# Spacing of the differential-attention heads' stages across the weight-streaming units in `window`

A Trainium2 kernel in raw Bass, reviewed for correctness before it was run.

## The reference

~~~python
import math
import jax, jax.numpy as jnp
from jax import lax
import numpy as np
D_MODEL = 2048
BATCH = 1
SEQ = 256
DEPTH = 1
MIX_WIDTH = D_MODEL
DIFF_WIDTH = MIX_WIDTH // 2
MLA_WIDTH = MIX_WIDTH - DIFF_WIDTH
DH_DIFF = 64
DV_DIFF = 2 * DH_DIFF
H_DIFF = DIFF_WIDTH // DV_DIFF
QK_NOPE = 128
QK_ROPE = 64
QK_HEAD = QK_NOPE + QK_ROPE
V_MLA = 128
H_MLA = MLA_WIDTH // V_MLA
Q_LORA = 512
KV_LORA = 256
ROPE_THETA = 10000.0
D_FF = ((8 * D_MODEL + 3 * 256 - 1) // (3 * 256)) * 256
REL_BUCKETS = 32
REL_MAX_DIST = 128
Q_BLOCK = 128
EPS = 1e-6
Q_DIFF_COLS = H_DIFF * 2 * DH_DIFF
K_DIFF_COLS = H_DIFF * 2 * DH_DIFF
V_DIFF_COLS = H_DIFF * DV_DIFF
IN_COLS = Q_DIFF_COLS + K_DIFF_COLS + V_DIFF_COLS + Q_LORA + KV_LORA + QK_ROPE
def rms_norm(x, g):
    xf = x.astype(jnp.float32)
    y = xf * lax.rsqrt(jnp.mean(xf * xf, axis=-1, keepdims=True) + EPS)
    return (y * g.astype(jnp.float32)).astype(x.dtype)
def t5_bucket(rel):
    nb = REL_BUCKETS // 2
    max_exact = nb // 2
    base = jnp.where(rel > 0, nb, 0)
    n = jnp.abs(rel)
    nf = jnp.maximum(n, 1).astype(jnp.float32)
    large = max_exact + (jnp.log(nf / max_exact) / math.log(REL_MAX_DIST / max_exact)
                         * (nb - max_exact)).astype(jnp.int32)
    large = jnp.minimum(large, nb - 1)
    return base + jnp.where(n < max_exact, n, large)
def rope_tables(seq):
    pos = jnp.arange(seq, dtype=jnp.float32)
    inv = 1.0 / (ROPE_THETA ** (jnp.arange(0, QK_ROPE, 2, dtype=jnp.float32) / QK_ROPE))
    ang = pos[:, None] * inv[None, :]
    return jnp.cos(ang)[:, None, :], jnp.sin(ang)[:, None, :]
def rope_tail(x, cos, sin):
    nope, pe = x[..., :QK_NOPE], x[..., QK_NOPE:]
    half = QK_ROPE // 2
    x1, x2 = pe[..., :half], pe[..., half:]
    c, s = cos.astype(x.dtype), sin.astype(x.dtype)
    return jnp.concatenate([nope, x1 * c - x2 * s, x2 * c + x1 * s], axis=-1)
def to_blocks(t):
    b, s = t.shape[:2]
    return jnp.moveaxis(t.reshape(b, s // Q_BLOCK, Q_BLOCK, *t.shape[2:]), 1, 0)
def from_blocks(t):
    t = jnp.moveaxis(t, 0, 1)
    return t.reshape(t.shape[0], t.shape[1] * t.shape[2], *t.shape[3:])
def differential_attention(q, k, v, lam, rel_bias):
    s = q.shape[1]
    scale = DH_DIFF ** -0.5
    k_pos = jnp.arange(s, dtype=jnp.int32)
    lam32 = lam.astype(jnp.float32)
    def block(args):
        q_blk, i = args
        logits = jnp.einsum('bqhcd,bkhcd->bchqk', q_blk, k).astype(jnp.float32) * scale
        q_pos = i * Q_BLOCK + jnp.arange(Q_BLOCK, dtype=jnp.int32)
        bias = rel_bias[t5_bucket(k_pos[None, :] - q_pos[:, None])]
        logits = logits + jnp.transpose(bias, (2, 0, 1)).astype(jnp.float32)
        p = jax.nn.softmax(logits, axis=-1)
        a = (p[:, 0] - lam32 * p[:, 1]).astype(v.dtype)
        return jnp.einsum('bhqk,bkhe->bqhe', a, v)
    out = lax.map(block, (to_blocks(q), jnp.arange(s // Q_BLOCK, dtype=jnp.int32)))
    return from_blocks(out)
def latent_attention(q, k, v):
    scale = QK_HEAD ** -0.5
    def block(q_blk):
        logits = jnp.einsum('bqhd,bkhd->bhqk', q_blk, k).astype(jnp.float32) * scale
        p = jax.nn.softmax(logits, axis=-1).astype(v.dtype)
        return jnp.einsum('bhqk,bkhd->bqhd', p, v)
    return from_blocks(lax.map(block, to_blocks(q)))
def first_inputs(seed: int = 0) -> dict:
    key = jax.random.key(seed)
    ks = jax.random.split(key, 24)
    f32 = jnp.float32
    L = DEPTH
    def w(k, shape, fan_in, scale=1.0):
        return jax.random.normal(k, shape, f32) * (scale * fan_in ** -0.5)
    def gain(k, shape):
        return 1.0 + 0.02 * jax.random.normal(k, shape, f32)
    return {
        "x": jax.random.normal(ks[0], (BATCH, SEQ, D_MODEL), f32),
        "c": jax.random.normal(ks[1], (BATCH, D_MODEL), f32),
        "rel_bias": 0.5 * jax.random.normal(ks[2], (REL_BUCKETS, H_DIFF), f32),
        "w_ada": w(ks[3], (L, D_MODEL, 6 * D_MODEL), D_MODEL, 0.5),
        "b_ada": 0.1 * jax.random.normal(ks[4], (L, 6 * D_MODEL), f32),
        "g_norm1": gain(ks[5], (L, D_MODEL)),
        "w_in": w(ks[6], (L, D_MODEL, IN_COLS), D_MODEL),
        "g_q_diff": gain(ks[7], (L, DH_DIFF)),
        "g_k_diff": gain(ks[8], (L, DH_DIFF)),
        "lambda_vecs": 0.1 * jax.random.normal(ks[9], (L, 4, DH_DIFF), f32),
        "g_subln": gain(ks[10], (L, DV_DIFF)),
        "g_q_a": gain(ks[11], (L, Q_LORA)),
        "w_q_b": w(ks[12], (L, Q_LORA, H_MLA * QK_HEAD), Q_LORA),
        "g_kv_a": gain(ks[13], (L, KV_LORA)),
        "w_kv_b": w(ks[14], (L, KV_LORA, H_MLA * (QK_NOPE + V_MLA)), KV_LORA),
        "g_q_mla": gain(ks[15], (L, QK_HEAD)),
        "g_k_mla": gain(ks[16], (L, QK_HEAD)),
        "w_out": w(ks[17], (L, MIX_WIDTH, D_MODEL), MIX_WIDTH),
        "g_norm2": gain(ks[18], (L, D_MODEL)),
        "w_gate": w(ks[19], (L, D_MODEL, D_FF), D_MODEL),
        "w_up": w(ks[20], (L, D_MODEL, D_FF), D_MODEL),
        "w_down": w(ks[21], (L, D_FF, D_MODEL), D_FF),
    }
def first_block(x, c, rel_bias, w_ada, b_ada, g_norm1, w_in, g_q_diff, g_k_diff, lambda_vecs,
              g_subln, g_q_a, w_q_b, g_kv_a, w_kv_b, g_q_mla, g_k_mla, w_out,
              g_norm2, w_gate, w_up, w_down):
    b, s, _ = x.shape
    cos, sin = rope_tables(s)
    c_act = jax.nn.silu(c)
    for l in range(DEPTH):
        lambda_init = 0.8 - 0.6 * math.exp(-0.3 * l)
        mod = c_act @ w_ada[l] + b_ada[l]
        sh1, sc1, gt1, sh2, sc2, gt2 = [m[:, None, :] for m in jnp.split(mod, 6, axis=-1)]
        h = rms_norm(x, g_norm1[l]) * (1 + sc1) + sh1
        proj = h @ w_in[l]
        o = 0
        q_d = proj[..., o:o + Q_DIFF_COLS].reshape(b, s, H_DIFF, 2, DH_DIFF); o += Q_DIFF_COLS
        k_d = proj[..., o:o + K_DIFF_COLS].reshape(b, s, H_DIFF, 2, DH_DIFF); o += K_DIFF_COLS
        v_d = proj[..., o:o + V_DIFF_COLS].reshape(b, s, H_DIFF, DV_DIFF); o += V_DIFF_COLS
        cq = proj[..., o:o + Q_LORA]; o += Q_LORA
        ckv = proj[..., o:o + KV_LORA]; o += KV_LORA
        k_pe = proj[..., o:o + QK_ROPE]
        lv = lambda_vecs[l]
        lam = (jnp.exp(jnp.sum(lv[0] * lv[1])) - jnp.exp(jnp.sum(lv[2] * lv[3]))
               + lambda_init)
        q_d = rms_norm(q_d, g_q_diff[l])
        k_d = rms_norm(k_d, g_k_diff[l])
        a_out = differential_attention(q_d, k_d, v_d, lam, rel_bias)
        a_out = (rms_norm(a_out, g_subln[l]) * (1.0 - lambda_init)).reshape(b, s, DIFF_WIDTH)
        q_m = (rms_norm(cq, g_q_a[l]) @ w_q_b[l]).reshape(b, s, H_MLA, QK_HEAD)
        kv = (rms_norm(ckv, g_kv_a[l]) @ w_kv_b[l]).reshape(b, s, H_MLA, QK_NOPE + V_MLA)
        k_nope, v_m = kv[..., :QK_NOPE], kv[..., QK_NOPE:]
        k_m = jnp.concatenate(
            [k_nope, jnp.broadcast_to(k_pe[:, :, None, :], (b, s, H_MLA, QK_ROPE))], axis=-1)
        q_m = rope_tail(rms_norm(q_m, g_q_mla[l]), cos, sin)
        k_m = rope_tail(rms_norm(k_m, g_k_mla[l]), cos, sin)
        b_out = latent_attention(q_m, k_m, v_m).reshape(b, s, MLA_WIDTH)
        mix = jnp.concatenate([a_out, b_out], axis=-1) @ w_out[l]
        x = x + gt1 * mix
        h2 = rms_norm(x, g_norm2[l]) * (1 + sc2) + sh2
        ffn = (jax.nn.silu(h2 @ w_gate[l]) * (h2 @ w_up[l])) @ w_down[l]
        x = x + gt2 * ffn
    return x
CONV_WIDTH = D_MODEL // 2
CONV_K = 3
HEAD_DIM = 128
ATTN_WIDTH = D_MODEL // 2
N_HEADS = ATTN_WIDTH // HEAD_DIM
D_FF_2 = 4 * D_MODEL
BLOCK_Q = 128
SPLIT_SIZES = (CONV_WIDTH, CONV_WIDTH, CONV_WIDTH,
               ATTN_WIDTH, ATTN_WIDTH, ATTN_WIDTH,
               N_HEADS, D_MODEL, D_MODEL)
IN_COLS_2 = sum(SPLIT_SIZES)
SPLIT_POINTS = tuple(int(v) for v in np.cumsum(SPLIT_SIZES)[:-1])
def rmsnorm(x, g):
    xf = x.astype(jnp.float32)
    y = xf * lax.rsqrt(jnp.mean(xf * xf, axis=-1, keepdims=True) + EPS)
    return (y * g.astype(jnp.float32)).astype(x.dtype)
def causal_dwconv(u, w):
    s = u.shape[1]
    up = jnp.pad(u, ((0, 0), (CONV_K - 1, 0), (0, 0)))
    y = w[0] * up[:, 0:s, :]
    for j in range(1, CONV_K):
        y = y + w[j] * up[:, j:j + s, :]
    return y
def forgetting_attention(q, k, v, log_f):
    b, s, h, d = q.shape
    nb = s // BLOCK_Q
    c = jnp.cumsum(log_f, axis=1).transpose(0, 2, 1)
    qh = q.transpose(0, 2, 1, 3)
    kh = k.transpose(0, 2, 1, 3)
    vh = v.transpose(0, 2, 1, 3)
    scale = float(d) ** -0.5
    q_blocks = qh.reshape(b, h, nb, BLOCK_Q, d).transpose(2, 0, 1, 3, 4)
    c_blocks = c.reshape(b, h, nb, BLOCK_Q).transpose(2, 0, 1, 3)
    k_pos = jnp.arange(s)
    def one_block(args):
        qb, cb, i = args
        logits = jnp.einsum('bhqd,bhkd->bhqk', qb, kh).astype(jnp.float32) * scale
        logits = logits + cb[..., :, None] - c[..., None, :]
        q_pos = i * BLOCK_Q + jnp.arange(BLOCK_Q)
        causal = k_pos[None, :] <= q_pos[:, None]
        logits = jnp.where(causal, logits, -jnp.inf)
        p = jax.nn.softmax(logits, axis=-1)
        return jnp.einsum('bhqk,bhkd->bhqd', p.astype(vh.dtype), vh)
    out = lax.map(one_block, (q_blocks, c_blocks, jnp.arange(nb)))
    return out.transpose(1, 0, 3, 2, 4).reshape(b, s, h * d)
def second_inputs(seed: int = 0) -> dict:
    key = jax.random.key(seed)
    ks = jax.random.split(key, 14)
    nrm = jax.random.normal
    x = nrm(ks[0], (BATCH, SEQ, D_MODEL), jnp.float32)
    g_mix = 1.0 + 0.02 * nrm(ks[1], (DEPTH, D_MODEL), jnp.float32)
    w_in = nrm(ks[2], (DEPTH, D_MODEL, IN_COLS_2), jnp.float32) * D_MODEL ** -0.5
    b_f = 2.0 + 0.5 * nrm(ks[3], (DEPTH, N_HEADS), jnp.float32)
    b_gate = 0.02 * nrm(ks[4], (DEPTH, 2 * D_MODEL), jnp.float32)
    conv_w = nrm(ks[5], (DEPTH, CONV_K, CONV_WIDTH), jnp.float32) * CONV_K ** -0.5
    w_conv_out = nrm(ks[6], (DEPTH, CONV_WIDTH, D_MODEL), jnp.float32) * CONV_WIDTH ** -0.5
    w_attn_out = nrm(ks[7], (DEPTH, ATTN_WIDTH, D_MODEL), jnp.float32) * ATTN_WIDTH ** -0.5
    w_mix_out = nrm(ks[8], (DEPTH, D_MODEL, D_MODEL), jnp.float32) * D_MODEL ** -0.5
    g_mlp = 1.0 + 0.02 * nrm(ks[9], (DEPTH, D_MODEL), jnp.float32)
    w_ff1 = nrm(ks[10], (DEPTH, D_MODEL, D_FF_2), jnp.float32) * D_MODEL ** -0.5
    w_ff2 = nrm(ks[11], (DEPTH, D_FF_2, D_MODEL), jnp.float32) * D_FF_2 ** -0.5
    g_final = 1.0 + 0.02 * nrm(ks[12], (D_MODEL,), jnp.float32)
    return {"x": x, "g_mix": g_mix, "w_in": w_in, "b_f": b_f, "b_gate": b_gate,
            "conv_w": conv_w, "w_conv_out": w_conv_out, "w_attn_out": w_attn_out,
            "w_mix_out": w_mix_out, "g_mlp": g_mlp, "w_ff1": w_ff1, "w_ff2": w_ff2,
            "g_final": g_final}
def second_block(x, g_mix, w_in, b_f, b_gate, conv_w, w_conv_out, w_attn_out,
              w_mix_out, g_mlp, w_ff1, w_ff2, g_final):
    b, s, _ = x.shape
    for l in range(DEPTH):
        h = rmsnorm(x, g_mix[l])
        z = jnp.einsum('bsd,dc->bsc', h, w_in[l])
        cb, cc, cv, q, k, v, f_logit, gate_c, gate_a = jnp.split(z, SPLIT_POINTS, axis=-1)
        conv_y = cb * causal_dwconv(cc * cv, conv_w[l])
        conv_branch = jnp.einsum('bsc,cd->bsd', conv_y, w_conv_out[l])
        log_f = jax.nn.log_sigmoid(f_logit.astype(jnp.float32) + b_f[l].astype(jnp.float32))
        attn = forgetting_attention(q.reshape(b, s, N_HEADS, HEAD_DIM),
                                    k.reshape(b, s, N_HEADS, HEAD_DIM),
                                    v.reshape(b, s, N_HEADS, HEAD_DIM), log_f)
        attn_branch = jnp.einsum('bsc,cd->bsd', attn, w_attn_out[l])
        gc = jax.nn.sigmoid(gate_c + b_gate[l, :D_MODEL])
        ga = jax.nn.sigmoid(gate_a + b_gate[l, D_MODEL:])
        merged = gc * conv_branch + ga * attn_branch
        x = x + jnp.einsum('bsd,de->bse', merged, w_mix_out[l])
        h = rmsnorm(x, g_mlp[l])
        u = jnp.square(jax.nn.relu(jnp.einsum('bsd,df->bsf', h, w_ff1[l])))
        x = x + jnp.einsum('bsf,fd->bsd', u, w_ff2[l])
    return rmsnorm(x, g_final)
def setup_inputs(seed=0):
    out = dict(first_inputs(seed))
    for name, value in second_inputs(seed + 1).items():
        if name != "x":
            out[name + "_2"] = value
    return out
def reference(
    x, c, rel_bias, w_ada, b_ada, g_norm1, w_in, g_q_diff, g_k_diff, lambda_vecs, g_subln,
    g_q_a, w_q_b, g_kv_a, w_kv_b, g_q_mla, g_k_mla, w_out, g_norm2, w_gate, w_up, w_down,
    g_mix_2, w_in_2, b_f_2, b_gate_2, conv_w_2, w_conv_out_2, w_attn_out_2, w_mix_out_2,
    g_mlp_2, w_ff1_2, w_ff2_2, g_final_2,
):
    x = first_block(
        x, c, rel_bias, w_ada, b_ada, g_norm1, w_in, g_q_diff, g_k_diff, lambda_vecs, g_subln,
        g_q_a, w_q_b, g_kv_a, w_kv_b, g_q_mla, g_k_mla, w_out, g_norm2, w_gate, w_up, w_down,
    )
    return second_block(
        x, g_mix_2, w_in_2, b_f_2, b_gate_2, conv_w_2, w_conv_out_2, w_attn_out_2, w_mix_out_2,
        g_mlp_2, w_ff1_2, w_ff2_2, g_final_2,
    )
_drawn_inputs = setup_inputs
def setup_inputs(seed=0):
    import zlib
    import numpy as np
    out = dict(_drawn_inputs(seed))
    spreads = {}
    factors = {'g_norm1': 8.0,
     'g_q_diff': 8.0,
     'g_k_diff': 8.0,
     'lambda_vecs': 8.0,
     'g_subln': 8.0,
     'g_q_a': 8.0,
     'g_kv_a': 8.0,
     'g_q_mla': 8.0,
     'g_k_mla': 8.0,
     'g_norm2': 6.931,
     'g_mix_2': 3.077,
     'b_gate_2': 8.0,
     'g_mlp_2': 15.387,
     'g_final_2': 7.314,
     'b_f_2': 4.275}
    for name, (base, spread) in spreads.items():
        noise = np.random.default_rng([zlib.crc32(name.encode()), seed]).standard_normal(out[name].shape)
        drawn = base * np.exp(spread * noise) if base else spread * noise
        out[name] = __import__('jax').numpy.asarray(drawn.astype(out[name].dtype))
    for name, factor in factors.items():
        out[name] = (out[name] * factor).astype(out[name].dtype)
    return out
~~~

## The kernel before

This version passed the check below.

Parts that the change does not touch are left out, as marked.

~~~python
import concourse.bass as bass
from concourse import mybir
from contextlib import ExitStack, contextmanager
import math
import numpy as np
F32 = mybir.dt.float32
F32R = mybir.dt.float32r
ACT = mybir.ActivationFunctionType
ALU = mybir.AluOpType
AX = mybir.AxisListType
P = 128
S = 256
TT = S // P
D = 2048
DC = D // P
NW = 512
UC = 2
DU = 2
RAW = 4
SPL = 4
AHEAD = 3
H = 8
EPS = 1e-6
F1 = 5632
F2 = 8192
Q_LORA, KV_LORA, ROPE, NOPE = 512, 256, 64, 128
QKH = NOPE + ROPE
LAM0 = 0.8 - 0.6 * math.exp(0.0)
SC_D = 64 ** -0.5
SC_M = QKH ** -0.5
SC_F = 128 ** -0.5
LAT = 3072
IN2_F = 6144
IN2_G = IN2_F + H
NADA = 6 * D // NW
MASKED = -1e30
# ... lines 37 to 48 left out
KV_PAIR = (0, 1, 2, 1)
C_ID, C_TRI, C_COS, C_SIN, C_MASK, C_END = 0, 128, 256, 320, 384, 512
SEGMENTS = ((0, 8), (8, 4), (12, 4))
LEAD = 2 * SEGMENTS[0][1]
NPRO = 32
PRO_RING = 4
GAPS = [0] * 12 + [2 * ((i + 1) * 24 // 39 - i * 24 // 39) for i in range(38)] + [0] * 3 + [2]
LAST_OUT = 2 * len(GAPS) - 1
ORDER = "".join("w" + "a" * g for g in GAPS)
# ... lines 58 to 60 left out
LOADS_W = [k for k, c in enumerate(ORDER) if c == "w"]
LOADS_A = [k for k, c in enumerate(ORDER) if c == "a"]
assert len(LOADS_A) == 4 * NADA - NPRO
PARTS = ("sh1", "sc1", "gt1", "sh2", "sc2", "gt2")
PROLOGUE = [(kind, k0, n) for k0, n in SEGMENTS for kind in (0, 1)]
GROUPS = PROLOGUE + [(kind, 8 * pair, 8) for kind, pair in ((3, 0), (4, 0), (3, 1), (2, 0), (2, 1), (4, 1))]
LOAD_OF = [(g, r) for g, (kind, k0, n) in enumerate(GROUPS) for r in range(n)]
WIDE = len(LOAD_OF)
# ... lines 69 to 147 left out
def build(nc, A, out, scr_bias, scr_x):
    ctx = ExitStack()
    with ctx:
        def sb(name, shape, dt=F32, c=ctx):
            return c.enter_context(nc.sbuf_tensor(name, shape, dt))
        def sem(name):
            return ctx.enter_context(nc.semaphore(name))
        sb("to_line", [P, 96])
        raw = sb("raw", [P, RAW, DU * UC * NW])
        w_hi = sb("w_hi", [P, SPL, UC * NW], F32R)
        w_lo = sb("w_lo", [P, SPL, UC * NW], F32R)
        with ExitStack() as c1:
            xT = sb("xT", [P, DC, S], F32, c1)
            early_mix = sb("early_mix", [P, 2, DU * UC * NW], F32, c1)
        mixT_hi = sb("mixT_hi", [P, DC, S], F32R)
        mixT_lo = sb("mixT_lo", [P, DC, S], F32R)
        with ExitStack() as c1:
            actT_hi = sb("actT_hi", [P, DC, S], F32R, c1)
            actT_lo = sb("actT_lo", [P, DC, S], F32R, c1)
        with ExitStack() as c1:
            q_nope = sb("q_nope", [P, H, S], F32, c1)
            k_nope = sb("k_nope", [P, H, S], F32, c1)
            q_rope = sb("q_rope", [P, H // 2, S], F32, c1)
            k_rope = sb("k_rope", [P, H // 2, S], F32, c1)
            v_mla = sb("v_mla", [P, TT, H * P], F32, c1)
        sb("stretch", [P, 2 * DC * S])
        x_res = sb("x_res", [P, TT, D])
        v_tok = sb("v_tok", [P, TT, H * P])
        wide = sb("wide", [P, TT, D])
        work = sb("work", [P, 2, TT * NW])
        stg, sq = work[:, 0, :], work[:, 1, :]
        tmp = sb("tmp", [P, 2, 2 * S])
        probs = sb("probs", [P, 4, S])
        att = sb("att", [P, 6 * S])
        attw = att[:, 0:2 * S].rearrange("p (t s) -> p t s", t=TT)
        attT = att[:, 2 * S:4 * S].rearrange("p (t s) -> p t s", t=TT)
        ostg = att[:, 4 * S:5 * S].rearrange("p (t d) -> p t d", t=TT)
        pst = att[:, 5 * S:6 * S].rearrange("p (t d) -> p t d", t=TT)
        cc = att[:, 0:4 * (S + 2)].rearrange("p (k s) -> p k s", k=4)
        cst = sb("cst", [P, C_END])
        cols1 = sb("cols1", [P, P])
        cols2 = sb("cols2", [P, P])
        mcol = sb("mcol", [P, len(PARTS), DC])
        part = sb("part", [P, NW])
        ssx = sb("ssx", [P, TT, D // NW])
        gains = sb("gains", [P, 256])
        gsub, gqr, gkr = gains[:, 0:128], gains[:, 128:192], gains[:, 192:256]
        turns_q = sb("turns_q", [P, 4, TT, ROPE // 2])
        bf = sb("bf", [P, H])
        lam = sb("lam", [P, 1])
        ss = sb("ss", [P, 16])
        rstd = sb("rstd", [P, 2, 16])
        half = sb("half", [P, 16])
        sspe = sb("sspe", [P, TT])
        kpe = sb("kpe", [P, TT, ROPE])
        kr = sb("kr", [P, TT, ROPE])
        rt = sb("rt", [P, 4, P])
        diag = rt[:, 0:TT, :]
        nmx = sb("nmx", [P, 4])
        rs = sb("rs", [P, 4])
        rr = sb("rr", [P, 4])
        ccol = sb("ccol", [P, DC, 32])
        ceff = sb("ceff", [P, TT, H])
        ones = sb("ones", [P, P])
        sel = sb("sel", [P, 2])
        f_raw = sb("f_raw", [P, DC, H])
        f_both = sb("f_both", [P, DC, 2 * H], F32R)
        lf = sb("lf", [P, 6, TT * H])
        cT = sb("cT", [P, S])
        relb = sb("relb", [32, H])
        lsc = sb("lsc", [P, 4])
        rows = tmp[:, 0, :].rearrange("p (a n) -> p a n", a=4)
        lvec = tmp[:, 1, 0:256]
        mirror = att[:, 0:P]
        lprod = tmp[:, 1, 256:384].rearrange("p (a d) -> p a d", a=2)
        hot = v_tok[0:32, 0, 0:512]
        brow = v_tok[0:H, 1, 0:512]
        gains_row = probs[0:1, :, :].rearrange("p a s -> p (a s)")
        gbias = probs[:, :, :].rearrange("p a s -> p (a s)").rearrange("p (g n) -> p g n", g=2)
        ident = cst[:, C_ID:C_ID + P]
        tri = cst[:, C_TRI:C_TRI + P]
        r_mix, r_mix2, r_mlp = kpe[:, 0, 0:TT], kpe[:, 0, TT:2 * TT], kpe[:, 1, 0:TT]
        cos = cst[:, C_COS:C_COS + 64].rearrange("p (t d) -> p t d", t=TT)
        sin = cst[:, C_SIN:C_SIN + 64].rearrange("p (t d) -> p t d", t=TT)
        cmask = cst[:, C_MASK:C_MASK + P]
        early = [early_mix[:, 0, :], early_mix[:, 1, :], wide[:, 0, :], wide[:, 1, :]]
        qT = x_res[:, 0, :].rearrange("p (h s) -> p h s", h=H)
        kT = x_res[:, 1, :].rearrange("p (h s) -> p h s", h=H)
        biasW = wide[:, :, :].rearrange("p t n -> p (t n)")[:, 0:H * 384]
        biasE = biasW.rearrange("p (h m) -> p h m", h=H)
        grow = v_tok[:, :, :].rearrange("p t n -> p (t n)")
        acc = [ctx.enter_context(nc.psum_tensor(f"acc{i}", [P, TT, NW], F32)) for i in range(3)]
        bank = [ctx.enter_context(nc.psum_tensor(f"bank{i}", [P, NW], F32)) for i in range(2)]
        lgt = acc[2][:, :, :].rearrange("p b (t s) -> p (b t) s", t=2)
        lgt2 = acc[2][:, :, 0:S]
        attT3 = att[:, 2 * S:2 * S + 3 * P]
        raw_in = [sem(f"raw_in{i}") for i in range(RAW)]
        early_in = [sem(f"early_in{i}") for i in range(PRO_RING)]
        hi_ready = sem("hi_ready")
        lo_ready = sem("lo_ready")
        unit_used = sem("unit_used")
        kv_summed = sem("kv_summed")
        even_used = sem("even_used")
        acc_free = [sem(f"acc_free{i}") for i in range(3)]
        bank_full = [sem(f"bank_full{i}") for i in range(2)]
        bank_free = [sem(f"bank_free{i}") for i in range(2)]
        bank_hi = sem("bank_hi")
        tmp_ready = sem("tmp_ready")
        tmp_used = sem("tmp_used")
        stg_ready = sem("stg_ready")
        act_ready = sem("act_ready")
        sq_ready = sem("sq_ready")
        ss_ready = sem("ss_ready")
        rstd_ready = sem("rstd_ready")
        rstd_used = sem("rstd_used")
        lgt_full = sem("lgt_full")
        lgt_scaled = sem("lgt_scaled")
        nmx_ready = sem("nmx_ready")
        p_ready = sem("p_ready")
        attw_ready = sem("attw_ready")
        o_ready = sem("o_ready")
        diag_ready = sem("diag_ready")
        ach = sem("ach")
        dch = sem("dch")
        pch = sem("pch")
        rows_in = sem("rows_in")
        cst_in = sem("cst_in")
        hot_in = sem("hot_in")
        gain_in = sem("gain_in")
        x_in = sem("x_in")
        part_ready = sem("part_ready")
        mod_ready = sem("mod_ready")
        brow_ready = sem("brow_ready")
        brow_out = sem("brow_out")
        bias_in = sem("bias_in")
        rows2_in = sem("rows2_in")
        bf_in = sem("bf_in")
        c_ready = sem("c_ready")
        col_ready = sem("col_ready")
        ada_used = sem("ada_used")
        lam_exp = sem("lam_exp")
        xb_in = sem("xb_in")
        gt_in = sem("gt_in")
        gt1_bias = sem("gt1_bias")
        gt2_bias = sem("gt2_bias")
        gt_used = sem("gt_used")
        xg_ready = sem("xg_ready")
        half_summed = sem("half_summed")
        half_ready = sem("half_ready")
        xg_summed = sem("xg_summed")
        x_ready = sem("x_ready")
        x_saved = sem("x_saved")
        gb_in = [sem(f"gb_in{i}") for i in range(2)]
        gb_used = sem("gb_used")
        f_in = sem("f_in")
        f_hi_ready = sem("f_hi_ready")
        f_split = sem("f_split")
        f_full = sem("f_full")
        f_copied = sem("f_copied")
        f_abs = sem("f_abs")
        f_exp = sem("f_exp")
        lf_ready = sem("lf_ready")
        c_taken = sem("c_taken")
        facc_done = sem("facc_done")
        const_set = sem("const_set")
        lam_sum = sem("lam_sum")
        conv_ready = sem("conv_ready")
        h_scaled = sem("h_scaled")
        h_ready = sem("h_ready")
        merged_ready = sem("merged_ready")
        r_kept = sem("r_kept")
        y_ready = sem("y_ready")
        y_scaled = sem("y_scaled")
        r_last = sem("r_last")
        y_out = sem("y_out")
        def window(v):
            todo = {-7: [("mirror", 0)], -6: [("mirror", 1)], -5: [("qk", 0), ("mirror", 2)], -4: [("mirror", 3)],
                    -3: [("mirror", 4), ("qkN", 0), ("qk", 2)], -2: [("mirror", 5), ("qkT", 0)],
                    -1: [("qkN", 2), ("v", 4)], 0: [("qkT", 2)], 7: [("qk", 1)], 9: [("qkN", 1)], 11: [("qkT", 1)],
                    15: [("qk", 3)], 17: [("qkN", 3)], 19: [("qkT", 3)], 23: [("v", 5)]}.get(v, [])
            w = v - 24
            if w == 7:
                todo.append(("lat0",))
            if w == 9:
                todo.append(("lat0N",))
            if w == 11:
                todo.append(("lat0T",))
            if w == 15:
                todo.append(("lat1",))
            if w == 16:
                todo.append(("lat1N",))
            if w == 18:
                todo.append(("lat1T",))
            todo += {17: [("qb", 0)], 18: [("qbN", 0)], 19: [("qb", 1)], 20: [("qbT", 0), ("qbN", 1)],
                     21: [("qb", 2)], 22: [("qbT", 1), ("qbN", 2)], 23: [("qb", 3)],
                     24: [("kvb", 0), ("qbT", 2), ("qbN", 3)]}.get(w, [])
            todo += {25: [("qbT", 3), ("kvbN", 0), ("kvb", 1)], 26: [("kvbT", 0), ("kvbN", 1), ("kvb", 2)],
                     27: [("kvbT", 1), ("kvbN", 2), ("kvb", 3)], 28: [("kvbT", 2), ("kvbN", 3)],
                     29: [("kvbT", 3)]}.get(w, [])
            for s, lag in (("dd", 10), ("dcN", 7), ("dc", 6), ("db", 5), ("daW", 3), ("daE", 2), ("da", 1)):
                for h in range(H):
                    if v - lag == 6 * h - h // 4:
                        todo.append((s, h))
            return todo
        def heads_at(u, exp_lag=0):
            todo = []
            order = (("haE", 1), ("ha", 0)) if exp_lag else (("ha", 0), ("haE", 0))
            for s, lag in (("hT", 3), ("ho", 4), ("haW", 1 + exp_lag)) + order:
                if u >= lag and (u - lag) % 2 == 0 and (u - lag) // 2 < H:
                    todo.append((s, (u - lag) // 2))
            return todo
        conv_cols = [base * 1024 + half_ * NW for half_ in range(2) for base in (1, 2, 0)]
        UNITS = DU * len(LOADS_W)
        block = ctx.enter_context(nc.Block())
        odd_bank = {}
        @block.tensor
        def _(pe):
            L = Ledger()
            def wait_bank():
                m = L.n.get("bank", 0)
                L.next("bank")
                b, before = m % 2, m // 2
                if before:
                    pe.wait_ge(bank_free[b], before if L.i is None else before + L.i * (L.per["bank"] // 2))
                return b, before + 1
            def taken(fill):
                pe.wait_ge(bank_free[fill[0]], fill[1])
            def unit(p, act, k0, first, last, width=NW, todo=()):
                u = L.n.get("unit", 0)
                if first:
                    m = L.n.get(("acc", p), 0)
                    L.next(("acc", p))
                    if m:
                        pe.wait_ge(acc_free[p], L.value(("acc", p), m))
                pe.wait_ge(lo_ready, L.next("unit"))
                for c in range(UC):
                    for t in range(TT):
                        for s, (x, w) in enumerate(((0, w_hi), (0, w_lo), (1, w_hi))):
                            last_mm = pe.matmul(acc[p][:, t, 0:width], act[x][:, k0 + c, t * P:(t + 1) * P],
                                                w[:, u % SPL, c * NW:c * NW + width],
                                                start=first and c == 0 and s == 0,
                                                stop=last and c == UC - 1 and s == 2)
                last_mm.then_inc(unit_used, 1)
                run(todo)
                modulate()
            opened = [0, 0]
            def part_sums(a):
                if a < NPRO:
                    src = early[a % PRO_RING]
                    pe.wait_ge(early_in[a % PRO_RING], 16 * (a // PRO_RING + 1))
                else:
                    ld = LOADS_A[a - NPRO]
                    src = raw[:, ld % RAW, :]
                    pe.wait_ge(raw_in[ld % RAW], L.landed(ld))
                g, r = LOAD_OF[a]
                n_ = GROUPS[g][2]
                if a < LEAD:
                    dst = acc[2][:, g, :]
                begins, ends = (r == 0, r == n_ - 1) if a < NPRO else (a % 2 == 0, a % 2 == 1)
                if a >= LEAD:
                    if begins:
                        opened[:] = wait_bank()
                    dst = bank[opened[0]]
                    if a >= NPRO and ends:
                        odd_bank[a] = tuple(opened)
                for j in range(4):
                    ins = pe.matmul(dst[32 * j:32 * j + 32, :], ccol[:, 2 * r + j // 2 if n_ == 8 else 4 * r + j, :],
                                    src[:, j * NW:(j + 1) * NW], start=begins, stop=ends)
                if a >= LEAD and ends:
                    ins.then_inc(bank_full[opened[0]], 1)
                else:
                    ins.then_inc(ada_used if a < NPRO else even_used, 1)
            def part_columns(n_):
                wide_ = n_ < len(GROUPS) and GROUPS[n_][2] == 8
                pe.wait_ge(part_ready, L.value("groups", sums_of(n_), 4))
                b, _ = wait_bank()
                for j in range(4):
                    if wide_:
                        ins = pe.matmul(bank[b][:, 2 * j:2 * j + 2], part[:, j * P:(j + 1) * P], sel[:, :], start=True,
                                        stop=True)
                    else:
                        ins = pe.matmul(bank[b][:, j:j + 1], part[:, j * P:(j + 1) * P], ones[:, 0:1], start=True,
                                        stop=True)
                ins.then_inc(bank_full[b], 1)
            def part_row(n_):
                pe.wait_ge(part_ready, L.value("groups", sums_of(n_), 4))
                for j in range(2):
                    b, _ = wait_bank()
                    if n_ < len(GROUPS):
                        pe.matmul(bank[b][:, :], sel[:, j:j + 1].broadcast_to([P, P]), part[:, :], start=True,
                                  stop=True).then_inc(bank_full[b], 1)
                    else:
                        pe.matmul(bank[b][:, 0:S], ones[:, :], part[:, j * S:(j + 1) * S], start=True,
                                  stop=True).then_inc(bank_full[b], 1)
            stages = {}
            def run(todo):
                for s in todo:
                    if s[0] in stages:
                        stages[s[0]](*s[1:])
            def modulate():
                for what, n_ in modulation(L.n["unit"] - 1):
                    if what != "part" or n_ < WIDE:
                        {"part": part_sums, "columns": part_columns, "row": part_row}[what](n_)
            ACTT, MIXT = (actT_hi, actT_lo), (mixT_hi, mixT_lo)
            def turn(src_of, n):
                b, m = wait_bank()
                for j in range(n):
                    ins = pe.transpose(bank[b][:, j * P:(j + 1) * P], src_of(j), ident)
                ins.then_inc(bank_full[b], 1)
                return b, m
            def normT(first=0, last=DC):
                if first == 0:
                    pe.wait_ge(diag_ready, L.next("diag"))
                for k in range(first, last, 2):
                    b, _ = wait_bank()
                    for c in range(2):
                        for t in range(TT):
                            ins = pe.matmul(bank[b][:, (2 * c + t) * P:(2 * c + t + 1) * P],
                                            x_res[:, t, (k + c) * P:(k + c + 1) * P], diag[:, t, :],
                                            start=True, stop=True)
                    ins.then_inc(bank_full[b], 1)
            def group(p, act, chunks, k0=0, width=NW, at=None, ready=None):
                for j in range(chunks // UC):
                    if ready:
                        ready(j)
                    unit(p, act, k0 + UC * j, j == 0, j == chunks // UC - 1, width)
                    if at and j in at:
                        at[j]()
            def normed_ready():
                base = L.n.get("tmp", 0)
                L.n["tmp"] = base + DC // 2
                return lambda j: pe.wait_ge(tmp_used, base + j + 1)
            def loop(count, per, body):
                with pe.Fori(0, count) as i:
                    with L.turns(i, count, per):
                        body(i)
            pe.wait_ge(cst_in, 16)
            def cols_of(a, n):
                pe.wait_ge((rows_in, rows2_in)[a], 16 * (len(ROWS1), len(ROWS2))[a])
                b, _ = wait_bank()
                pe.transpose(bank[b][:, 0:n], rows[0:n, a, :], ident[0:n, 0:n]).then_inc(bank_full[b], 1)
            cols_of(0, NROW1)
            pe.wait_ge(hot_in, 48)
            b, _ = wait_bank()
            pe.matmul(bank[b][0:H, :], relb[:, :], hot, start=True, stop=True).then_inc(bank_full[b], 1)
            pe.wait_ge(c_ready, 1)
            pe.wait_ge(const_set, 3)
            def gain_columns():
                pe.wait_ge(gain_in, 16 * 4)
                b, _ = wait_bank()
                pe.matmul(bank[b][:, 0:NW], ones[0:1, :], gains_row[:, 0:NW], start=True, stop=True) \
                    .then_inc(bank_full[b], 1)
            def mirror_chunk(n_):
                pe.wait_ge(bias_in, 16)
                b, _ = wait_bank()
                pe.matmul(bank[b][:, :], mirror, biasW[:, n_ * NW:(n_ + 1) * NW], start=True, stop=True) \
                    .then_inc(bank_full[b], 1)
            todo_of = {"part": part_sums, "columns": part_columns, "x": lambda k: normT(k, k + 2),
                       "gains": gain_columns, "rows": lambda: cols_of(1, NROW2)}
            for s in prologue():
                if s[0] in todo_of:
                    todo_of[s[0]](*s[1:])
            fills = {}
            def qkT(g):
                pe.wait_ge(stg_ready, L.next("stg"))
                for t in range(TT):
                    fills["qk", g, t] = turn(lambda j: stg[:, t * NW + j * P:t * NW + (j + 1) * P], 4)
            def latT(nch):
                pe.wait_ge(stg_ready, L.next("stg"))
                for k in range(0, nch, 2):
                    turn(lambda j: stg[:, (j % 2) * NW + (k + j // 2) * P:(j % 2) * NW + (k + j // 2 + 1) * P], 4)
                    L.next("tmp")
            def qkvT(kind, g):
                pe.wait_ge(stg_ready, L.next("stg"))
                w_ = QKH if kind == "q" else P
                fills[kind, g, 0] = turn(lambda j: stg[:, (2 * (j % 2) + j // 2) * w_:(2 * (j % 2) + j // 2) * w_ + P], 4)
                fills[kind, g, 1] = turn(lambda j: pst[:, j, :], 2)
            def attwT(h):
                pe.wait_ge(attw_ready, L.next("attw"))
                fills["p", h] = turn(lambda j: attw[:, j % 2, (j // 2) * P:(j // 2 + 1) * P], 4)
            def lgt_wait():
                m = L.n.get(("acc", 2), 0)
                L.next(("acc", 2))
                if m:
                    pe.wait_ge(acc_free[2], m)
            def da(h):
                if h in (0, 4):
                    for g in (h // 4, h // 4 + 2):
                        for t in range(TT):
                            taken(fills["qk", g, t])
                if h == 4:
                    pe.wait_ge(acc_free[1], 3)
                lgt_wait()
                for c in range(2):
                    for t in range(TT):
                        ins = pe.matmul(lgt[:, 2 * c + t, :], qT[64 * c:64 * c + 64, h, t * P:(t + 1) * P],
                                        kT[64 * c:64 * c + 64, h, :], start=True, stop=True)
                ins.then_inc(lgt_full, 1)
            def dc(h):
                taken(fills["p", h])
                b, m = wait_bank()
                for t in range(TT):
# ... lines 550 to 967 left out
        def _(act):
            L = Ledger()
# ... lines 970 to 1439 left out
        def _(dve):
            L = Ledger()
# ... lines 1442 to 1572 left out
            ACTT, MIXT = (actT_hi, actT_lo), (mixT_hi, mixT_lo)
# ... lines 1574 to 2133 left out
def kernel(**inputs):
# ... lines 2135 to 2140 left out
    for name, a in list(inputs.items()) + [("consts", consts), ("onehot", onehot)]:
# ... lines 2142 to 2145 left out
        aps[name] = nc.dram_tensor("in_" + name, a.shape, _mybir.dt.from_np(a.dtype), kind="ExternalInput").ap()
    out = nc.dram_tensor("out", (1, S, D), F32, kind="ExternalOutput").ap()
    scr_bias = nc.dram_tensor("bias_by_distance", [H, 512], F32).ap()
    scr_x = nc.dram_tensor("x_between", [P, TT * D], F32).ap()
# ... lines 2150 to 2152 left out
MATRICES = ("w_ada", "w_in", "w_q_b", "w_kv_b", "w_out", "w_gate", "w_up", "w_down", "w_in_2", "w_conv_out_2",
            "w_attn_out_2", "w_mix_out_2", "w_ff1_2", "w_ff2_2")
~~~

## The change

The eight differential-attention heads run as small stages slotted between the large projection units, and `window(v)` tells every engine which stages follow unit `v`. The change spaces successive heads five units apart instead of six, with one extra unit from the fifth head on. The attention then finishes about five units earlier and overlaps the latent projections more tightly. All engines read the same table, so the order of bank fills and semaphore counts moves together.

~~~diff
--- before.py
+++ after.py
@@ -345,9 +345,9 @@
                      27: [("kvbT", 1), ("kvbN", 2), ("kvb", 3)], 28: [("kvbT", 2), ("kvbN", 3)],
                      29: [("kvbT", 3)]}.get(w, [])
             for s, lag in (("dd", 10), ("dcN", 7), ("dc", 6), ("db", 5), ("daW", 3), ("daE", 2), ("da", 1)):
                 for h in range(H):
-                    if v - lag == 6 * h - h // 4:
+                    if v - lag == 5 * h + h // 4:
                         todo.append((s, h))
             return todo
         def heads_at(u, exp_lag=0):
             todo = []
~~~

## The check

The check is the build for the chip, then a run in the instruction-level simulator with its race detector on. The run must end, and the outputs must be finite and agree with the reference within bounds. The ways it can end:

A. it passes
B. a data race: two accesses to the same memory (SBUF, PSUM or DRAM) that nothing orders, a PSUM bank conflict among them
C. a semaphore race: a wait that different increments can meet, or an increment or clear that is not ordered with a wait and can change what the wait sees
D. deadlock or hang: instructions wait on each other for ever, whether the build finds the cycle, the simulator stops, or the run times out
E. NaN or inf turns up in an output or on the way
F. wrong values: finite, but they differ from the reference by more than the check allows
G. a read of memory that was never written or still holds another tile's data, or an access out of bounds
H. the build refuses the kernel: no space, an operand or instruction that the hardware rules do not allow, or a check of the builder such as low-precision accumulation
I. the chip stops the program with an error

## The review, before the run

**What moves.** A stage of head `h` runs at `v = lag + start(h)`.
- Old starts: 0, 6, 12, 18, 23, 29, 35, 41.
- New starts: 0, 5, 10, 15, 21, 26, 31, 36.
- The `da` stage (lag 1) of head 4 moves from v=24 to v=22. The last `dd` moves from v=51 to v=46.

**Producers, which do not move.** `("qk", 1)` stays at 7, `("qk", 3)` at 15, `("qkT", 3)` at 19 and `("v", 5)` at 23. The groups are eight units each, so `v` columns 4..7 (group 5) occupy units 16 to 23. The group is evacuated only after unit 23.

**Queries and keys, heads 4 to 7.** `da(4)` waits `taken(fills["qk", g, t])` for groups 1 and 3. Their transposes are issued at v=11 and v=19, before v=22, so `fills` has the keys and the copies can finish. Safe.

**Values for heads 4 to 7 (least trusted).** `da` also contains `if h == 4: pe.wait_ge(acc_free[1], 3)`.
- The first three groups end at v=-5, -3 and -1. Their tails interleave two units apart, which fits three accumulators open at once: group 0 in `acc[1]`, group 2 in `acc[0]`, group 4 in `acc[2]`.
- `acc[2]` then becomes `lgt`. `lgt_wait` at `da(0)` therefore also covers the evacuation of `v` group 4.
- Groups 1, 3 and 5 alternate over the two remaining accumulators.
- If the alternation is 1, 0, 1, `acc_free[1]` counts 1 for group 0, 2 for group 1 and 3 for group 5.
- If it is 0, 1, 0, the third count would come from `lat0` at v=31, and the old `da(4)` at v=24 could never have passed.

So the literal 3 most plausibly means that `v` group 5 has been evacuated, at v=23. That is also what `dc(4)` needs before it reads `v_tok`. The visible start of `dc` waits on `fills["p", h]` and, in `wait_bank`, on `bank_free`.

**Order on the tensor engine.** `unit` issues its matmuls and then calls `run(todo)`.
- In the old table, `da(4)` ran after unit 24, one unit past the end of group 5.
- In the new table it runs after unit 22, so the in-order PE stream stops at `acc_free[1] >= 3` before it has issued unit 23.
- The evacuation of group 5 needs unit 23's matmuls, and unit 23 sits behind the wait.
- ACT and DVE then starve on the missing unit, and weight staging stops when its slots fill. Nothing else can raise the count.

The PE accumulator assignment and the DVE/ACT evacuation are left out of the excerpt. This count is inferred from the old version having passed.

**Other places checked.**
- Head 0 keeps its times, and heads 1 to 3 use only groups 0, 2 and 4, which are complete before v=0. Safe.
- `lgt` in `acc[2]`: `da(h+1)` comes at start+6, after `daE` and `daW` of head `h` at +2 and +3, and `lgt_wait` counts its release. Safe.
- `attw` and `attT`: `db(h)` comes at +5 and the next `daW` at +8. `dd(h)` and `db(h+1)` now share a `v`, with `dd` first in the stage list. This looks ordered, though the consumer waits are not shown.
- Bank parity: `wait_bank` numbers fills in program order, and all engines walk the same table, so moving stages keeps the counts aligned.
- Shapes, dtypes and numerics do not change, and no uninitialised read is introduced.

**Chances.** A 6%, B 4%, C 1%, D 85%, E 0.5%, F 2%, G 1%, H 0.4%, I 0.1%.

Forecast: D

## The result

The version deadlocked.

~~~text
DeadlockException: Deadlock detected!
simulate(): machine quiescent with 16 timeline(s) still parked — deadlock:
  core 0 I-11486: parked on SemWait { wait: SyncWait { sync_type: semaphore, id: 126, ant_name: Some("ss_ready"), wait_mode: sem_ge_imm, wait_value: Some(10), wait_reg: None }, receive_overhead_ns: 8 }
  core 0 I-1162: parked on SemWait { wait: SyncWait { sync_type: semaphore, id: 114, ant_name: Some("acc_free1"), wait_mode: sem_ge_imm, wait_value: Some(3), wait_reg: None }, receive_overhead_ns: 12 }
  core 0 I-11997: parked on SemWait { wait: SyncWait { sync_type: semaphore, id: 129, ant_name: Some("lgt_full"), wait_mode: sem_ge_imm, wait_value: Some(5), wait_reg: None }, receive_overhead_ns: 7 }
  core 0 I-11998: parked on DeviceAcquire { device: Engine { engine: DVE, component: WAIT_STAGE }, role: OTHER, parts: DeviceParts { mask: 65535, mode: 0 } }
  core 0 I-12000: parked on DeviceAcquire { device: Engine { engine: DVE, component: WAIT_STAGE }, role: OTHER, parts: DeviceParts { mask: 65535, mode: 0 } }
  core 0 I-8159: parked on SemWait { wait: SyncWait { sync_type: semaphore, id: 112, ant_name: Some("even_used"), wait_mode: sem_ge_imm, wait_value: Some(8), wait_reg: None }, receive_overhead_ns: 0 }
  core 0 I-9271: parked on SemWait { wait: SyncWait { sync_type: semaphore, id: 110, ant_name: Some("unit_used"), wait_mode: sem_ge_imm, wait_value: Some(48), wait_reg: None }, receive_overhead_ns: 8 }
  core 0 I-9273: parked on DeviceAcquire { device: Engine { engine: Activation, component: WAIT_STAGE }, role: OTHER, parts: DeviceParts { mask: 65535, mode: 0 } }
  core 0 I-9274: parked on DeviceAcquire { device: Engine { engine: Activation, component: WAIT_STAGE }, role: OTHER, parts: DeviceParts { mask: 65535, mode: 0 } }
  core 0 I-9275: parked on DeviceAcquire { device: Engine { engine: Activation, component: WAIT_STAGE }, role: OTHER, parts: DeviceParts { mask: 65535, mode: 0 } }
  core 0 I-9276: parked on DeviceAcquire { device: Engine { engine: Activation, component: WAIT_STAGE }, role: OTHER, parts: DeviceParts { mask: 65535, mode: 0 } }
  core 0 I-9278: parked on DeviceAcquire { device: Engine { engine: Activation, component: WAIT_STAGE }, role: OTHER, parts: DeviceParts { mask: 65535, mode: 0 } }
  Core 0: PE waits for ACT, ACT waits for PE.
  The program has branches, so an instruction said to be still to come may never run.
[cut]
~~~

## The repair

A later version passed the same check. Against the failing version:

~~~diff
--- before.py
+++ after.py
@@ -529,27 +529,27 @@
                 m = L.n.get(("acc", 2), 0)
                 L.next(("acc", 2))
                 if m:
                     pe.wait_ge(acc_free[2], m)
             def da(h):
                 if h in (0, 4):
                     for g in (h // 4, h // 4 + 2):
                         for t in range(TT):
                             taken(fills["qk", g, t])
-                if h == 4:
-                    pe.wait_ge(acc_free[1], 3)
                 lgt_wait()
                 for c in range(2):
                     for t in range(TT):
                         ins = pe.matmul(lgt[:, 2 * c + t, :], qT[64 * c:64 * c + 64, h, t * P:(t + 1) * P],
                                         kT[64 * c:64 * c + 64, h, :], start=True, stop=True)
                 ins.then_inc(lgt_full, 1)
             def dc(h):
+                if h == 4:
+                    pe.wait_ge(acc_free[1], 3)
                 taken(fills["p", h])
                 b, m = wait_bank()
                 for t in range(TT):
                     for k in range(TT):
                         ins = pe.matmul(bank[b][:, t * P:(t + 1) * P], attT[:, k, t * P:(t + 1) * P],
                                         v_tok[:, k, h * P:(h + 1) * P], start=(k == 0), stop=(k == 1))
                 ins.then_inc(bank_full[b], 1)
             def dd(h):
                 pe.wait_ge(o_ready, h + 1)
~~~

## Which parts matter

Each of these was run through the same check:

- only the part of the repair at lines 538 to 539 (from `if h == 4:`) of the failing version: passed the check
- only the part of the repair at lines 547 to 547 (from `taken(fills["p", h])`) of the failing version: deadlocked, as before

## Why

**Cause.** The edited line `if v - lag == 5 * h + h // 4:` moves the head stages earlier. For `da` (lag 1) of head 4, the old rule `6 * h - h // 4` gives 23 + 1 = 24. The new rule gives 21 + 1 = 22. The stage itself was left as it was, and it holds a wait tied to a fixed point in the projection stream: `if h == 4:` / `pe.wait_ge(acc_free[1], 3)`.

`("v", 5)` sits at v=23 in the same table. The old `da(4)` came one unit after it, and the new one comes one unit before it.

**Unit numbers.** The first three groups of eight units end at v=-5, -3 and -1, so 24 units most plausibly precede v=0. Then v=22 is unit 46 and v=23 is unit 47, counting from zero. `unit` adds 1 to `unit_used` on its last matmul and then calls `run(todo)`. When `da(4)` is reached, `unit_used` has received 47 increments.

**Code order on PE.** The waiter, `pe.wait_ge(acc_free[1], 3)` in `da(4)`, comes first. The matmuls of unit 47 come after it in the same stream.

- PE is parked on `acc_free1` >= 3.
- ACT is parked on `unit_used` >= 48, which is unit 47.
- The tool closes the cycle: "PE waits for ACT, ACT waits for PE."
- `lgt_full` >= 5 is parked as well. Four heads have given their `lgt_full`, and the fifth is the `then_inc(lgt_full, 1)` at the end of `da(4)`, behind the parked wait.

The parked waits on `ss_ready` and `even_used` fit as followers. The excerpt does not show the code of these waits; it does show `part_sums` on PE raising `even_used`.

**Repair.** Deleting the two lines in `da` is the cure. That part alone passed the check. The stage reads `qT` and `kT` and writes `lgt`. Those are covered by the `taken(fills["qk", g, t])` calls and by `lgt_wait()`. It touches neither `acc[1]` nor `v_tok`, so the wait protected nothing that `da` itself uses.

The lines added in `dc` do not remove the deadlock. With them alone, the old wait stays in `da` and the run deadlocked as before. In `dc(4)`, at v = 21 + 6 = 27, the wait is harmless, because unit 47 already precedes it on PE. It states the order on `v_tok` before the matmuls that read heads 4 to 7.

The version without any such wait also passed, race detector included. Something else therefore appears to order `dc(4)` after the values in this schedule, perhaps the chain behind `fills["p", h]`.

**Not settled.**
- The lines that assign accumulators and evacuate group 5 are left out, so it is inferred that the third `acc_free[1]` is that group's release.
- The ACT wait on `unit_used` >= 48 could belong to that evacuation or to the reuse of a weight slot: with `SPL = 4`, unit 51 reuses the slot of unit 47. Either way it needs unit 47.
- Which instruction orders `v_tok` for `dc(4)` when the added wait is absent is not shown.

## On a chip

Yes, the kernel would most likely hang on a chip: the wait stands before unit 47's matmuls in the tensor engine's own stream, and in the simulator nothing else raised the count (the code that raises it is left out of the excerpt). The Trainium skill's page on debugging hangs names an unsatisfiable set of semaphore waits as a cause of kernel hangs, and its TensorE page says matmuls start and complete in program order, with only weight loads pulled ahead. This was not run on a chip.

## The review in hindsight

The review was right, and the deciding step was to set the moved stage against a producer that did not move: "In the new table it runs after unit 22, so the in-order PE stream stops at `acc_free[1] >= 3` before it has issued unit 23." The review's "unit 22" and "unit 23" are values of `v`. The tool's `unit_used` >= 48 matches v=23 if 24 units precede v=0.

What made this possible was opening `da` instead of stopping at the table, since the diff touches only the table. The meaning of the literal 3 was inferred from the old version having passed, and the review said so. The tool's parked wait on `acc_free1` at 3 agrees with it.

The remark that `dc(4)` needs the values, and that its visible start waits on `fills["p", h]` and, in `wait_bank`, on `bank_free`, points at the line the later version added. The run without that line passed, so the concern was fair but did not show up in this schedule. No real flaw stands out.

## What to carry to other kernels

When a table of stage positions is changed, list every wait inside the stages that names a fixed count, and find the instruction that raises each count. If that instruction depends on work later in the waiter's own in-order stream, the kernel deadlocks, even when every engine reads the same table. Put a wait in the stage that reads the guarded data: here it stood in `da`, which did not use that data, and the later version moved it to `dc`. The run with the wait removed passed too, but that does not show that a wait can be dropped in another kernel: first find what else orders the guarded data.
